# A change to a kernel

A Trainium2 kernel in Tile. Each change is traced through the code before it is run; then its result is given, and at the end why.

## The inputs

From the reference program:

~~~python
D_MODEL = 1024
BATCH = 1
SEQ = 512
DEPTH = 2
GRID_W = 64
CTX_LEN = 256
D_A = D_MODEL // 2
D_B = D_MODEL // 2
HEAD_B = 64
H_B = D_B // HEAD_B
R_W = 64
R_A = 64
R_G = 128
N_GROUPS = 4
EXP_PER_GROUP = 8
N_EXPERTS = N_GROUPS * EXP_PER_GROUP
TOP_K = 2
D_FF_EXPERT = D_MODEL // 2
MOE_BLOCK = 128
NORM_EPS = 1e-6
GN_EPS = 64e-5
RW_COLS = 3 * D_B + 2 * R_W + 2 * R_A + R_G
RW_START = 3 * D_A
N_IN = RW_START + RW_COLS + 2 * D_MODEL
IN_SPLITS = (D_A, 2 * D_A, RW_START, RW_START + RW_COLS, RW_START + RW_COLS + D_MODEL)
RW_SPLITS = (D_B, 2 * D_B, 3 * D_B, 3 * D_B + R_W, 3 * D_B + 2 * R_W,
             3 * D_B + 2 * R_W + R_A, 3 * D_B + 2 * R_W + 2 * R_A)
kernel_name = "hybrid_conv_rwkv7_hmoe_diffusion_trunk"
_drawn_inputs = setup_inputs
def setup_inputs(seed: int = 0) -> dict:
    key = jax.random.key(seed)
    ks = iter(jax.random.split(key, 40))
    nrm = lambda shape, s: jax.random.normal(next(ks), shape, jnp.float32) * s
    L, D = DEPTH, D_MODEL
    return {
        "x": nrm((BATCH, SEQ, D), 1.0),
        "c": nrm((BATCH, D), 1.0),
        "ctx": nrm((BATCH, CTX_LEN, D), 1.0),
        "c_ctx": nrm((D,), 1.0),
        "w_mod": nrm((L, D, 6 * D), 0.5 * D ** -0.5),
        "b_mod": nrm((L, 6 * D), 0.02),
        "norm1_g": 1.0 + nrm((L, D), 0.02),
        "norm2_g": 1.0 + nrm((L, D), 0.02),
        "w_in": nrm((L, D, N_IN), D ** -0.5),
        "shift_mu": jax.random.uniform(next(ks), (L, RW_COLS), jnp.float32),
        "conv_w": nrm((L, 3, D_A), 3 ** -0.5),
        "w_up": nrm((L, 2, R_W, D_B), 0.1 * R_W ** -0.5),
        "w0": jax.random.uniform(next(ks), (L, 2, D_B), jnp.float32, -6.5, -1.5),
        "a_up": nrm((L, 2, R_A, D_B), 0.5 * R_A ** -0.5),
        "a0": nrm((L, 2, D_B), 0.1),
        "g_up": nrm((L, R_G, D_B), R_G ** -0.5),
        "k_k": 0.85 + nrm((L, D_B), 0.02),
        "k_a": 1.0 + nrm((L, D_B), 0.02),
        "r_k": nrm((L, H_B, HEAD_B), 0.1),
        "lnx_g": 1.0 + nrm((L, D_B), 0.02),
        "lnx_b": nrm((L, D_B), 0.02),
        "w_a_out": nrm((L, D_A, D), D_A ** -0.5),
        "w_b_out": nrm((L, D_B, D), D_B ** -0.5),
        "w_o": nrm((L, D, D), D ** -0.5),
        "router_g": nrm((L, D, N_GROUPS), D ** -0.5),
        "router_g_b": nrm((L, N_GROUPS), 0.01),
        "router_e": nrm((L, D, N_EXPERTS), D ** -0.5),
        "router_e_b": nrm((L, N_EXPERTS), 0.01),
        "exp_w1": nrm((L, N_EXPERTS, D, D_FF_EXPERT), D ** -0.5),
        "exp_w3": nrm((L, N_EXPERTS, D, D_FF_EXPERT), D ** -0.5),
        "exp_w2": nrm((L, N_EXPERTS, D_FF_EXPERT, D), D_FF_EXPERT ** -0.5),
        "final_g": 1.0 + nrm((D,), 0.02),
    }
def setup_inputs(seed=0):
    import zlib
    import numpy as np
    out = dict(_drawn_inputs(seed))
    spreads = {}
    factors = {'norm1_g': 3.615,
     'norm2_g': 8.482,
     'w_up': 28.773,
     'a0': 7.18,
     'k_k': 161.63,
     'k_a': 5.924,
     'lnx_g': 64.0,
     'lnx_b': 64.0,
     'router_g_b': 20.767,
     'router_e_b': 34.147,
     'final_g': 23.624}
    for name, (base, spread) in spreads.items():
        noise = np.random.default_rng([zlib.crc32(name.encode()), seed]).standard_normal(out[name].shape)
        drawn = base * np.exp(spread * noise) if base else spread * noise
        out[name] = jnp.asarray(drawn.astype(out[name].dtype))
    for name, factor in factors.items():
        out[name] = (out[name] * factor).astype(out[name].dtype)
    return out
~~~

## The kernel

This version passes the check below. Parts that the changes do not touch are left out, as marked.

~~~python
import math
from contextlib import ExitStack
import numpy as np
import concourse.bass as bass
import concourse.tile as tile
from concourse import mybir
F32 = mybir.dt.float32
F32R = mybir.dt.float32r
BF = mybir.dt.bfloat16
I32 = mybir.dt.int32
AF = mybir.ActivationFunctionType
ALU = mybir.AluOpType
AX = mybir.AxisListType
PSUM = bass.MemoryType.PSUM
P = 128
D = 1024
KT = 8
NC_ = 256
NL = 512
T = NC_ + NL
C = 64
NCK = T // C
CCK = NC_ // C
RD = (0, 2)
BO, UP, NO, GA, SC = 7, (0, 2, 4, 6), 5, 1, (4, 6)
NH = 2
# ... lines 27 to 33 stand in the diff
PAUSE = ((2,), (1, 3))
RUN = ((0, 3), (0, 1, 2))
MAN = lambda E: {E.SP, E.PE}
HOLD = (2, 2)
TAIL = 1.0
FILL = (0.75, 0.75)
H = 6
NE = 32
SETS = ((0, 1), (2, 3), (7, 8), (6, 9), (5, 10), (4, 11))
CAP = 64
# ... lines 44 to 49 stand in the diff
PV = {}
_o = 0
for _n, _w in (("n1", 8), ("n2", 8), ("bmod", 48), ("mu", 15), ("cw", 12), ("w0", 8), ("a0", 8),
               ("k_k", 4), ("k_a", 4), ("r_k", 4), ("lng", 4), ("lnb", 4)):
    PV[_n] = slice(_o, _o + _w)
# ... lines 55 to 58 left out
for _n, _w in (("ident", 128), ("mask", 128), ("bones", 128), ("bmean", 128), ("ones", 128), ("ii", 64), ("tri", 128),
               ("i64", 64), ("sel", 2), ("i8", 8), ("i4", 4), ("i24", 24), ("i64k", 12), ("tok", 6)):
    CO[_n] = slice(_o, _o + _w)
    _o += _w
NCO = _o
def constants():
# ... lines 65 to 67 left out
    c[:, CO["ident"]] = p == q
    s = p % C
    t = q % C
    c[:, CO["mask"]] = np.where(q < C, s < t, s <= t)
    c[:, CO["bones"]] = (p // 64) == (q // 64)
    c[:, CO["bmean"]] = ((p // 64) == (q // 64)) * (-1.0 / 64)
    c[:, CO["ones"]] = 1.0
# ... lines 75 to 84 left out
    m[:, :T] = (np.arange(T) % C) != 0
    m[:, T:] = np.eye(32, dtype=np.float32).reshape(1, 1024)
    return c, m
def rap(ap, off, dims):
    return bass.AP(tensor=ap.tensor, offset=ap.offset + off, ap=[list(ap.ap[0])] + [list(d) for d in dims])
def pieces(t, d):
    a = t[:]
    if d == 0:
        return [(0, NCK, rap(a, 0, [[C, NCK], [1, C]]))]
    return [(0, CCK, rap(a, NC_ - 1, [[-C, CCK], [-1, C]])),
            (CCK, NCK, rap(a, T - 1, [[-C, NCK - CCK], [-1, C]]))]
class Trunk:
# ... lines 97 to 100 left out
    def sb(self, pool, shape, name, dtype=F32, bufs=None, tag=None):
        kw = {} if bufs is None else {"bufs": bufs}
        return pool.tile(shape, dtype, name=name, tag=tag or name, **kw)
    def psum(self, tag, shape=None, bufs=1):
        return self.pp.tile(shape or [P, NL], F32, name=tag, tag=tag, bufs=bufs)
    def build(self):
        nc, tc, t = self.nc, self.tc, self.t
        with ExitStack() as es:
            cp = es.enter_context(tc.tile_pool(name="cp", bufs=1))
            self.cp = cp
            self.dram = es.enter_context(tc.tile_pool(name="dr", bufs=1, space=bass.MemoryType.DRAM))
# ... lines 112 to 119 left out
            for i, v in enumerate((1e-6, 1e-12, 64e-5, 0.0)):
                nc.vector.memset(self.eps[:, i:i + 1], v)
            nc.scalar.activation(th, cv, AF.Tanh, scale=0.5)
# ... lines 123 to 125 left out
            self.wp = es.enter_context(tc.tile_pool(name="wp", bufs=2, side="left", reuse_waits="tile"))
            self.L = []
            for l in range(2):
                d = {"pv": self.sb(cp, [P, NPV], f"pv{l}"), "mod": self.sb(cp, [P, 48, 2], f"mod{l}"),
                     "am1": self.sb(cp, [P, KT, 2], f"am1{l}"), "am2": self.sb(cp, [P, KT, 2], f"am2{l}"),
                     "g1h": self.sb(cp, [P, KT, 2], f"g1h{l}")}
# ... lines 132 to 138 stand in the diff
    def zero_rows(self, pool):
        nc = self.nc
        z = self.sb(pool, [P, 128], "zrow")
        nc.gpsimd.memset(z, 0.0)
        v = self.bufY[NE * CAP:].rearrange("(p r) d -> p (r d)", p=P)
        n = v.shape[1]
        for i in range(0, n, 1024):
            nc.sync.dma_start(v[:, i:i + 1024].rearrange("p (a d) -> p a d", d=128),
                              rap(z[:], 0, [[0, 8], [1, 128]]))
            yield
    def layer(self, l):
# ... lines 150 to 152 left out
        self.full = not self.last
        self.sl = slice(0 if self.full else NC_, T)
        self.segs = [slice(NC_, T), slice(0, NC_)] if self.full else [slice(NC_, T)]
        self.c0 = 0 if self.full else CCK
# ... lines 157 to 159 left out
        dr = self.dram
# ... lines 161 to 173 left out
        if self.stop == "mix":
            nc.sync.dma_start(t["dbg"], self.xm)
        else:
            self.moe()
            if self.stop == "x1":
                nc.sync.dma_start(t["dbg"], self.xm)
        if self.stop == "mix":
# ... lines 181 to 183 left out
            self.mp.release()
            self.rp.release()
# ... lines 186 to 188 left out
    def weights(self, src):
        w = self.wp.tile([P, 512], F32, name="wr", tag="wr", bufs=3)
        self.nc.sync.dma_start(w, src)
        wh = self.wp.tile([P, 512], F32R, name="wh", tag="wh", bufs=2)
        wl = self.wp.tile([P, 512], F32R, name="wl", tag="wl", bufs=2)
        self.split(wh, wl, w)
        return wh, wl
# ... lines 196 to 199 left out
    def mod_products(self, ps, w, h, n):
        for i in range(n):
            kt = h + i
            self.nc.tensor.matmul(ps[32 * (kt % 4):32 * (kt % 4) + 32, :], self.sc[:, kt, :], w[:, i, :],
                                  start=kt < 4, stop=kt >= KT - 4)
    def mod_rows(self, ps, pool, bufs):
        row = self.sb(pool, [P, 512], "mrow", bufs=bufs)
        self.nc.scalar.activation(row, ps, AF.Copy)
        return row
    def mod_sums(self, l, g, ns, row, tag, bufs):
        ps = self.psum(tag, [P, 4, 2], bufs)
        for m in range(4):
            self.nc.tensor.matmul(ps[:, m, :], row[:, m * P:(m + 1) * P], self.k["sel"], start=True, stop=True)
        self.mod_store(l, g, ns, ps)
    def modulate(self, l, g, pool, loads=()):
        ps = self.psum("pd", bufs=3)
        for h in (0, 4):
            self.mod_products(ps, self.mod_load(l, g, h, 4, pool, 6), h, 4)
            yield
        for src, dst in loads:
            self.nc.sync.dma_start(dst, src)
        self.mod_sums(l, g, 2, self.mod_rows(ps, pool, 2), "pc", 2)
    def mod_store(self, l, g, ns, ps):
        nc, d = self.nc, self.L[l]
        b = d["pv"][:, PV["bmod"]][:, 4 * g:4 * g + 4].unsqueeze(2).to_broadcast([P, 4, ns])
        nc.vector.tensor_tensor(d["mod"][:, 4 * g:4 * g + 4, :ns], ps[:, :, :ns], b, op=ALU.add)
        def scale(g, n, out):
            m = slice(4 * (g % 2), 4 * (g % 2) + 4)
            nc.vector.scalar_tensor_tensor(out[:, m, :ns], d["mod"][:, 4 * g:4 * g + 4, :ns], 1.0,
                                           d["pv"][:, PV[n]][:, m].unsqueeze(2).to_broadcast([P, 4, ns]),
                                           op0=ALU.add, op1=ALU.mult)
        if g in (2, 3):
            scale(g, "n1", d["am1"])
        if g in (4, 5):
            m = slice(4 * (g % 2), 4 * (g % 2) + 4)
# ... lines 235 to 239 left out
        nc.scalar.activation(out, ps, AF.Ln, bias=self.eps[:, eps:eps + 1], scale=scale)
        nc.scalar.activation(out, out, AF.Exp, scale=-0.5)
    def rs_cols(self, pool, ps, n, scale, eps, name, wide=1):
        V = self.nc.vector
        v = self.sb(pool, [P, n], name + "v")
        g = self.sb(pool, [P, n], name + "g", I32)
        z = self.sb(pool, [P, n], name + "z")
        r = self.sb(pool, [P, n, wide], name + "r")
        V.tensor_scalar(v, ps, scale, eps, op0=ALU.mult, op1=ALU.add)
        V.tensor_scalar(g, v[:].bitcast(I32), -0.5, 1597463007.0, op0=ALU.mult, op1=ALU.add)
        y = g[:].bitcast(F32)
        for i in range(3):
            V.tensor_tensor(z, y, y, op=ALU.mult)
            V.scalar_tensor_tensor(z, z, -0.5, v, op0=ALU.mult, op1=ALU.mult)
            if i < 2:
                V.scalar_tensor_tensor(y, z, 1.5, y, op0=ALU.add, op1=ALU.mult)
        V.scalar_tensor_tensor(r, z[:].unsqueeze(2).to_broadcast([P, n, wide]), 1.5,
                               y.unsqueeze(2).to_broadcast([P, n, wide]), op0=ALU.add, op1=ALU.mult)
        return r
    def spread(self, out, col):
        self.nc.tensor.matmul(out, col.to_broadcast([P, P]), self.k["ident"], start=True, stop=True)
    def split(self, hi, lo, src):
        self.nc.scalar.activation(hi, src, AF.Copy)
        self.nc.vector.tensor_tensor(lo, src, hi, op=ALU.subtract)
    def dense_parts(self, src, hh, hl, nk, ctx=True, apart=False, tag="pd"):
# ... lines 265 to 269 left out
        W = {}
        for group in [[o] for o in outs] if apart else [outs]:
            for kt in range(nk):
# ... lines 273 to 275 left out
                wh, wl = W[kt // 4 * 4]
# ... lines 277 to 301 left out
    def startup(self):
        nc, tc, k, V = self.nc, self.tc, self.k, self.nc.vector
        with tc.tile_pool(name="np", bufs=1, side=self.B, reuse_waits="tile") as np_:
            x = self.sb(np_, [P, KT, T], "xin")
            segs = (slice(NC_, T), slice(0, NC_))
# ... lines 307 to 314 left out
            def shifted(kts):
                for kt in kts:
                    h = self.sb(np_, [P, T], "nh", bufs=NH)
                    for s, q in enumerate(segs):
                        nc.scalar.activation(h[:, q], x[:, kt, q], AF.Identity, bias=self.mod[:, kt, s:s + 1],
                                             scale=self.am1[:, kt, s:s + 1])
                    self.split(self.hh[:, kt, :], self.hl[:, kt, :], h)
            with tc.high_priority(offset=10000), tc.manual_schedule(engines=MAN(E)):
# ... lines 323 to 333 left out
                    nc.tensor.matmul(ps[:, i:i + 1], acc[:, i * P:(i + 1) * P], k["ones"][:, :1], start=True, stop=True)
# ... lines 335 to 337 left out
                rows = [self.psum("pA", bufs=2)[:, :s.stop - s.start] for s in segs]
# ... lines 339 to 352 left out
    def stage_dense(self):
        nc, tc, t, l, pv, full, sl = self.nc, self.tc, self.t, self.l, self.pv, self.full, self.sl
# ... lines 355 to 360 left out
        dp = self.dp = tc.alloc_tile_pool(name=f"dp{l}", bufs=1, side=self.B, reuse_waits="tile")
# ... lines 362 to 371 left out
        V = nc.vector
# ... lines 373 to 408 left out
                sq = self.sb(dp, [P, T], "t0", bufs=3)
# ... lines 410 to 453 left out
        for _ in range(PRE[l]):
            next(self.filler)
        for _ in self.bonus:
# ... lines 457 to 459 left out
    def shift(self, i, c, out, ctx=True, sides={}):
# ... lines 461 to 465 left out
        segs = self.w_in(i, ctx, sides)
# ... lines 467 to 478 left out
        V = nc.vector
# ... lines 480 to 487 left out
        bon = self.sb(self.dp, [P, T], "t0", bufs=3)
# ... lines 489 to 494 left out
    def prep(self, p, kx, kk, v, r, th_, ta_):
        nc, full, pool = self.nc, self.full, self.dp
        V = nc.vector
# ... lines 498 to 502 left out
        for d in range(2):
            th, ta = th_[d], ta_[d]
            KB = self.sb(pool, [P, NCK, 2, C], "KB")
            RR = self.sb(pool, [P, NCK, 2, C], "RR", bufs=2)
# ... lines 507 to 516 left out
            m = self.sb(pool, [P, T], "t0", bufs=3)
            nc.scalar.activation(m, ta, AF.Identity, scale=self.kav[:, 0, p:p + 1], bias=self.kav[:, 1, p:p + 1])
            V.tensor_tensor(m, m, kx, op=ALU.mult)
            b = self.sb(pool, [P, T], "t0", bufs=3)
# ... lines 521 to 547 left out
    def fillers(self, fp, mods):
# ... lines 549 to 555 left out
        loaded, rows, done = [], [], []
# ... lines 557 to 577 left out
        for j in range(4):
            i0 = 15 + 3 * j
# ... lines 580 to 632 left out
    def stage_scan(self):
        nc, tc, t, l = self.nc, self.tc, self.t, self.l
        fp = self.fp
        self.sp = tc.alloc_tile_pool(name=f"sp{l}", bufs=1, side=self.B, reuse_waits="tile")
# ... lines 637 to 695 left out
    def loads(self, a, i, tag):
        nc, sp = self.nc, self.sp
        bufs = 2
        if tag == "i" and IP[self.l]:
            sp = self.fp
        KB = self.sb(sp, [P, 2, 2, P], "KB" + tag, bufs=bufs)
        nc.sync.dma_start(KB, self.dKB[a][:, i])
        RR = self.sb(sp, [P, 2, 2, P], "RR" + tag, bufs=bufs)
        nc.sync.dma_start(RR, self.dRR[a][:, i])
        return KB, RR
    def inverses(self, a, gi):
# ... lines 707 to 712 left out
        for i in range(H):
            AM = self.sb(sp, [P, 2, 2, 2, P], "AM", bufs=AMB[l])
            AMs.append(AM)
            KB, RR = self.loads(a, gi * H + i, "i")
# ... lines 717 to 726 left out
            for q, (d, b) in enumerate(quad):
                rows = slice(32 * q, 32 * q + 32)
# ... lines 729 to 748 left out
        for q, (d, b) in enumerate(quad):
            rows = slice(32 * q, 32 * q + 32)
# ... lines 751 to 755 left out
        for j in range(0, NU, N2):
# ... lines 757 to 765 left out
            for d in range(2):
                qb = slice(96 - 64 * d, 128 - 64 * d)
                nc.scalar.activation(Yb[qb], ps[qb, :N2, :], AF.Copy)
            yield 2
            for u in range(N2):
                for d in range(2):
                    qa = slice(64 - 64 * d, 96 - 64 * d)
                    qb = slice(96 - 64 * d, 128 - 64 * d)
                    nc.tensor.matmul(ps2[qa, u, :], Yb[qb, u, :], Rc[qb, j + u, :], start=True, stop=True)
            for d in range(2):
                qa = slice(64 - 64 * d, 96 - 64 * d)
                nc.scalar.activation(Rf[qa, j:j + N2, 32:64], ps2[qa, :N2, :], AF.Copy)
            yield 1
        self.inv = AMs, Rf
    def chunk(self, a, i):
        nc, sp, k = self.nc, self.sp, self.k
        KB, RR = self.loads(a, i, "s")
        if i:
            nc.gpsimd.tensor_tensor(RR, RR, self.PC[:, 2 * a:2 * a + 2, :, i - 1:i].to_broadcast([P, 2, 2, P]),
# ... lines 785 to 790 left out
        ps = self.psum("pA", [P, 2, P], 2)
        for pr in range(2):
            nc.tensor.transpose(ps[:, pr, :], vfb[:, pr], k["ident"])
        nc.scalar.activation(VU[0:64, 0], ps[0:64], AF.Copy)
        nc.scalar.activation(VU[64:128, 1], ps[64:128], AF.Copy)
        yield 1
        KTr = None
        if i < NCK - 1:
            ps = self.psum("py", [P, 2, 2, P])
            for pr in range(2):
                for d in range(2):
                    nc.tensor.transpose(ps[:, pr, d, :], KB[:, pr, d], k["ident"])
            KTr = self.sb(sp, [P, 2, 2, P], "KTr", bufs=2)
            nc.scalar.activation(KTr, ps, AF.Copy)
            yield 1
        self.ch = RR, VU, KTr
    def step(self, a, i, AMs, Rf, RR, VU, KTr, nxt):
        nc, sp, k = self.nc, self.sp, self.k
        hq = [slice(h * 64, h * 64 + 64) for h in range(2)]
# ... lines 810 to 817 left out
        S = self.St[a, i % 2]
        if 0 < i < NCK - 1:
            S0 = self.sb(sp, [P, 2, 2, C], "S0", bufs=2)
            for q in hq:
                nc.gpsimd.tensor_tensor(S0[q], S[q, :, :, q],
                                        self.PC[q, 2 * a:2 * a + 2, :, i - 1:i].to_broadcast([C, 2, 2, C]), op=ALU.mult)
        ps = self.psum("pc", [P, 2, P], 2)
        for pr in prs:
            for d in range(2):
                ur = slice(64 - 64 * d, 128 - 64 * d)
                if i:
                    nc.tensor.matmul(ps[ur, pr], RR[:, pr, d, :C], S[:, pr, d, :], start=True, stop=False)
            for h, q in enumerate(hq):
                for d in range(2):
                    ur = slice(64 - 64 * d, 128 - 64 * d)
                    nc.tensor.matmul(ps[ur, pr, q], AM[:, d, pr, h, :C], VU[:, d, pr, q], start=i == 0,
                                     stop=i == 0 or h == 1)
        W = self.sb(sp, [P, 2, P], "W")
        nc.scalar.activation(W, ps, AF.Copy)
        yield 2
        ps = self.psum("pc", [P, 2, P], 2)
        for pr in prs:
            for h, q in enumerate(hq):
                for d in range(2):
                    ur = slice(64 - 64 * d, 128 - 64 * d)
                    nc.tensor.matmul(ps[ur, pr, q], Rf[ur, ui + 2 * pr + h, :], W[ur, pr, q], start=True, stop=True)
        nc.vector.tensor_copy(VU[64:128, 0], ps[64:128])
        nc.scalar.activation(VU[0:64, 1], ps[0:64], AF.Copy)
        yield 2
        if i < NCK - 1:
            ps = self.psum("pc", [P, 2, 2, C], 2)
            for pr in prs:
                for d in range(2):
                    for h, q in enumerate(hq):
                        nc.tensor.matmul(ps[q, pr, d, :], KTr[:, pr, d, q], VU[:, d, pr, q], start=True, stop=True)
            Sn = self.St[a, (i + 1) % 2]
            for q in hq:
# ... lines 855 to 858 left out
            yield 1
        yield from nxt
        if i >= self.c0:
            ps = self.psum("py", [P, 2, 2, C])
# ... lines 863 to 869 stand in the diff
            yf = Y[:, :, i * C:(i + 1) * C]
            yr = rap(Y[:], m * C + C - 1, [[T, 2], [-1, C]])
            for y, q in ((yf, ps[:, :, 0, :]), (yr, ps[:, :, 1, :])):
                if i < m:
                    nc.scalar.activation(y, q, AF.Copy)
                else:
                    nc.vector.tensor_tensor(y, y, q, op=ALU.add)
        yield 2
    def readout(self, a, c):
        nc, sp, pv, k = self.nc, self.sp, self.pv, self.k
        V = nc.vector
# ... lines 881 to 884 left out
        y = rap(self.Yt[a][:], c[0] * C, [[T, 2], [(c[1] - c[0]) * C, 2], [1, C]])
        ps = self.psum("pA", [P, 2, P], 2)
# ... lines 887 to 891 left out
        yield RD[0]
        ps = self.psum("pA", [P, 2, 2], 2)
        for pr in range(2):
            nc.tensor.matmul(ps[:, pr, :], sq[:, pr, :], k["bones"][:, 0:P:C], start=True, stop=True)
        r = self.rs_cols(sp, ps[:].rearrange("p a b -> p (a b)"), 4, 1.0 / C, 64e-5, "y", C)
        yield RD[1]
        ps = self.psum("pA", [P, 2, P], 2)
        for pr in range(2):
            nc.tensor.matmul(ps[:, pr, :], r[:, 2 * pr:2 * pr + 2].rearrange("p h t -> p (h t)"), k["ident"],
                             start=True, stop=True)
        V.tensor_tensor(yc, yc, ps, op=ALU.mult)
        for pr in range(2):
            p = 2 * a + pr
            V.scalar_tensor_tensor(yc[:, pr, :], yc[:, pr, :], pv[:, PV["lng"]][:, p:p + 1], bg[:, pr, 0, :],
                                   op0=ALU.mult, op1=ALU.add)
            V.scalar_tensor_tensor(yc[:, pr, :], yc[:, pr, :], pv[:, PV["lnb"]][:, p:p + 1], bg[:, pr, 1, :],
                                   op0=ALU.add, op1=ALU.mult)
            d = self.dyb[p][:, c[0] * C:c[0] * C + C]
            nc.sync.dma_start(rap(d, 0, [[(c[1] - c[0]) * C, 2], [1, C]]), two(yc[:])[:, pr])
    def stage_out(self):
        nc, tc, t, l, sl, full, k = self.nc, self.tc, self.t, self.l, self.sl, self.full, self.k
        V = nc.vector
        self.xp = tc.alloc_tile_pool(name=f"xp{l}", bufs=1, side=self.A)
        x = self.xm = self.sb(self.xp, [P, KT, T], "xm")
        self.mp = tc.alloc_tile_pool(name=f"mp{l}", bufs=1, side=self.A, reuse_waits="tile")
        self.t0 = lo = self.sl.start
        nt = self.nt = (T - lo) // P
        rp = self.rp = tc.alloc_tile_pool(name=f"rp{l}", bufs=1, side=self.B)
# ... lines 920 to 942 left out
        lgp = self.psum("py", [P, nt, 36])
        for m in range(8):
# ... lines 945 to 950 left out
            nc.scalar.activation(sq[:, sl], x[:, m, sl], AF.Square)
            if m:
                V.tensor_tensor(acc[:, sl], acc[:, sl], sq[:, sl], op=ALU.add)
            for i in range(nt):
# ... lines 955 to 960 stand in the diff
            nc.tensor.matmul(ps[:, i:i + 1], acc[:, lo + i * P:lo + i * P + P], k["ones"][:, :1], start=True, stop=True)
# ... lines 962 to 968 stand in the diff
            i = slice(0, 2) if s else slice(nt - 4, nt)
            V.tensor_tensor(lg[:, i, :], lg[:, i, :], self.lgc[:, s:s + 1, :].to_broadcast([P, i.stop - i.start, 36]),
                            op=ALU.add)
    def seg(self, i):
        return 1 if self.t0 + i * P < NC_ else 0
    def route_consts(self):
        nc, t, l, rp, k = self.nc, self.t, self.l, self.rp, self.k
        V, G = nc.vector, nc.gpsimd
        ns = 2 if self.full else 1
        rt = self.sb(rp, [P, KT, 36], "rt")
        nc.sync.dma_start(rt, t["router"][l])
        rb = self.sb(rp, [P, 36], "rb")
        nc.sync.dma_start(rb, t["rbias"][l].to_broadcast([P, 36]))
        self.tri = self.sb(rp, [P, P], "trib", BF)
        V.tensor_copy(self.tri, k["tri"])
        self.one = self.sb(rp, [P, P], "oneb", BF)
# ... lines 985 to 992 stand in the diff
            rts = self.sb(rp, [P, KT, 36], "rts")
            V.tensor_tensor(rts, rt, shift.to_broadcast([P, KT, 36]), op=ALU.mult)
            ps = self.psum("pc", [P, 36], 2)
# ... lines 996 to 1009 stand in the diff
        i = self.wn
        self.wn += 1
        er, ez, ex = RING[self.l]
        i %= er + ez + ex
        pool, tag, bufs = ((self.ep, "er", er) if i < er else (self.ep2, "ez", ez) if i < er + ez else
                           (self.bp, "ex", ex))
# ... lines 1016 to 1018 left out
    def prefetch(self, n, queue=None):
        t, l = self.t, self.l
        if self.stop != "mix":
            for i in range(self.wn, self.wn + n):
                w, g = ("w1", "w3", "w2")[i % 6 // 2], i % 2
                self.ahead.append(self.expert_weights(t[w][l, i // 6], g * (2 if w == "w2" else 4),
                                                      D if w == "w2" else 512, queue))
    def moe(self):
# ... lines 1027 to 1030 left out
        self.bp = tc.alloc_tile_pool(name=f"bp{l}", bufs=1, side=self.B, reuse_waits="tile")
        self.gathered = []
        with tc.manual_schedule(engines={mybir.EngineType.Pool}):
            for e in range(2):
                self.gathered.append(self.gather(self.slot[:, e:e + 1]))
        self.prefetch(RING[l][2])
        for e in range(NE):
            self.block(self.slot[:, e:e + 1], self.bufY[e * CAP:(e + 1) * CAP, :],
# ... lines 1039 to 1041 left out
        n = 1 if self.full else 0
        for i in range(n):
            e = nc.values_load(self.ovt[0:1, i:i + 1], engines=[mybir.EngineType.SP], min_val=0, max_val=NE - 1)
            self.block(self.slot_over[:, i:i + 1], self.bufY[(NE + i) * CAP:(NE + i + 1) * CAP, :],
                       *self.chosen(e))
        self.overflow(n)
        self.bp.release()
        self.ep2.release()
        self.ep.release()
        self.combine()
        self.pp.release()
        self.mp.release()
    def route(self):
        e = mybir.EngineType
# ... lines 1056 to 1086 stand in the diff
            return ap.to_broadcast([P] + shape)
        def first(vals, m, iota, n, name):
            eq = s_([nt, n], name + "q")
            V.tensor_tensor(eq, vals, bc(m.unsqueeze(2), [nt, n]), op=ALU.is_equal)
            V.scalar_tensor_tensor(eq, eq, -100.0, bc(iota.unsqueeze(1), [nt, n]), op0=ALU.mult, op1=ALU.add)
            ix = s_([nt], name + "i")
            V.tensor_reduce(ix, eq, axis=AX.X, op=ALU.min)
            V.tensor_scalar(ix, ix, 100.0, None, op0=ALU.add)
            oh = s_([nt, n], name + "o")
            V.tensor_tensor(oh, bc(iota.unsqueeze(1), [nt, n]), bc(ix.unsqueeze(2), [nt, n]), op=ALU.is_equal)
            return ix, oh
# ... lines 1098 to 1105 stand in the diff
                        op=ALU.mult)
        le = s_([nt, 8], "le")
        V.reduce_sum(le, pr.rearrange("p t g e -> p t e g"), axis=AX.X)
        em = s_([nt], "em")
        V.reduce_max(em, le, axis=AX.X)
        V.tensor_tensor(le, le, bc(em.unsqueeze(2), [nt, 8]), op=ALU.subtract)
        nc.scalar.activation(le, le, AF.Exp)
        ge = self.gexp = self.sb(mp, [P, nt, 4], "ge")
# ... lines 1114 to 1121 stand in the diff
        ex = self.sb(mp, [P, 2, nt], "ex")
        for j in range(2):
            m = s_([nt], f"m{j}")
            V.reduce_max(m, le, axis=AX.X)
            ix, oh = first(le, m, k["i8"], 8, f"t{j}")
# ... lines 1127 to 1133 left out
        ps = self.psum("pd", [P, nt + 1, NE], 3)
        for i in range(nt + 1):
            for s in range(min(i, nt)):
                nc.tensor.matmul(ps[:, i, :], self.one, M[:, s, :], start=s == 0, stop=s == nt - 1)
            if i < nt:
# ... lines 1139 to 1146 stand in the diff
        V.reduce_sum(pos, tmp, axis=AX.X)
        pt = self.psum("pd", [CAP, NE], 3)
        Q = s_([2, nt, CAP], "Q")
        for j in range(2):
            V.tensor_tensor(Q[:, j], bc(k["i64"].unsqueeze(1), [nt, CAP]), bc(pos[:, j].unsqueeze(2), [nt, CAP]),
# ... lines 1152 to 1154 left out
        count = self.sb(mp, [P, NE], "count")
        V.tensor_copy(count, ps[:, nt, :])
        self.slot = self.sb(mp, [CAP, NE], "slot", I32)
        V.tensor_copy(self.slot, pt)
        self.places = count, pos, oh2, ex
    def route_rest(self):
        nt, mp, k, V = self.nt, self.mp, self.k, self.nc.vector
        count, pos, oh2, ex = self.places
        def s_(shape, name, dtype=F32):
            return self.sb(mp, [P] + shape, name, dtype)
        def w_(shape, tag):
            n = {"yo": D, "hs": 512}[tag]
# ... lines 1167 to 1173 stand in the diff
            return ap.to_broadcast([P] + shape)
        cmp_ = w_([NE, 12], "hs")
        V.tensor_tensor(cmp_, bc(count[:].unsqueeze(2), [NE, 12]), bc(k["i64k"].unsqueeze(1), [NE, 12]), op=ALU.is_gt)
        nov = s_([NE], "nov")
        V.reduce_sum(nov, cmp_, axis=AX.X)
        ic = s_([NE], "ic")
        V.tensor_tensor_scan(ic, data0=k["ones"][:, :NE], data1=nov, initial=0.0, op0=ALU.mult, op1=ALU.add)
        V.tensor_tensor(nov, ic, nov, op=ALU.subtract)
        ge = w_([2 * nt, 12], "hs")
# ... lines 1183 to 1185 left out
        V.reduce_sum(nb, ge, axis=AX.X)
        q = s_([2 * nt], "q")
        V.scalar_tensor_tensor(q, nb, -float(CAP), p2, op0=ALU.mult, op1=ALU.add)
        tmp = w_([2 * nt, NE], "hs")
        V.tensor_tensor(tmp, oh2[:].rearrange("p j t e -> p (j t) e"), bc(nov[:].unsqueeze(1), [2 * nt, NE]), op=ALU.mult)
        bs = s_([2 * nt], "bs")
        V.reduce_sum(bs, tmp, axis=AX.X)
        V.tensor_tensor(bs, bs, nb, op=ALU.add)
        V.scalar_tensor_tensor(bs, bs, float(NE - 1), x2, op0=ALU.add, op1=ALU.subtract)
        V.scalar_tensor_tensor(bs, nb, 1.0, bs, op0=ALU.is_ge, op1=ALU.mult)
        V.tensor_tensor(bs, bs, x2, op=ALU.add)
        self.rows = s_([nt, 2], "rows", I32)
        V.scalar_tensor_tensor(self.rows[:].rearrange("p t j -> p j t"), bs[:].rearrange("p (j t) -> p j t", j=2),
                               float(CAP), q[:].rearrange("p (j t) -> p j t", j=2), op0=ALU.mult, op1=ALU.add)
        V.tensor_scalar(bs, bs, -float(NE), None, op0=ALU.add)
        B = w_([2 * nt, NOV], "hs")
# ... lines 1202 to 1205 left out
        Q = w_([2 * nt, CAP], "yo")
        V.tensor_tensor(Q, bc(k["i64"].unsqueeze(1), [2 * nt, CAP]), bc(q[:].unsqueeze(2), [2 * nt, CAP]), op=ALU.is_equal)
        ps = self.psum("pd", bufs=3)[:CAP, :NOV]
        for i in range(2 * nt):
            self.nc.tensor.matmul(ps, Q[:, i, :], B[:, i, :], start=i == 0, stop=i == 2 * nt - 1)
        self.slot_over = self.sb(mp, [CAP, NOV], "slotv", I32)
        V.tensor_copy(self.slot_over, ps)
        pg = s_([nt], "pg")
        V.reduce_sum(pg, self.gexp, axis=AX.X)
        V.reciprocal(pg, pg)
        den = s_([nt], "den")
        V.reduce_sum(den, self.gates, axis=AX.X)
        V.reciprocal(den, den)
        V.tensor_tensor(den, den, pg, op=ALU.mult)
        V.tensor_tensor(self.gates, self.gates, bc(den.unsqueeze(2), [nt, 2]), op=ALU.mult)
        cmp2 = w_([NOV, NE], "yo")
        V.tensor_tensor(cmp2, bc(ic.unsqueeze(1), [NOV, NE]), bc(k["i24"].unsqueeze(2), [NOV, NE]), op=ALU.is_le)
        ove = s_([NOV], "ove")
        V.reduce_sum(ove, cmp2, axis=AX.X)
# ... lines 1225 to 1238 stand in the diff
        xs = self.sb(self.bp, [P, KT, CAP], "xs", bufs=2)
        nc.scalar.activation(xs, ps, AF.Copy)
        def mm(out, a, src, nk, n):
            step = 2048 // n
            for g in range(0, nk, step):
                w = self.ahead.pop(0) if self.ahead else self.expert_weights(src, g, n)
                for i in range(0, step, 2):
                    for c in range(0, n, 512):
                        for h in range(2):
                            kt = g + i + h
                            nc.tensor.matmul(out[h * CAP:(h + 1) * CAP, c:c + 512], a[:, kt, :],
                                             w[:, i + h, c:c + 512], start=kt < 2, stop=kt >= nk - 2)
        pt = self.psum("pt", [P, 2, 4, CAP])
# ... lines 1252 to 1258 stand in the diff
                nc.scalar.activation(hs, ps, AF.Copy)
            for c in range(4):
                nc.tensor.matmul(pt[:, i, c, :], hs[:, c * P:(c + 1) * P], k["ii"], start=True, stop=True)
        hid = self.sb(self.bp, [P, 4, CAP], "hid", bufs=2)
        nc.scalar.activation(hid, pt[:, 0], AF.Silu)
        nc.vector.tensor_tensor(hid, hid, pt[:, 1], op=ALU.mult)
        py = self.psum("py", [P, D])
        mm(py, hid, w2, 4, D)
        yo = self.sb(self.bp, [P, D], "yo", bufs=2)[:CAP, :]
        nc.scalar.activation(yo, py[CAP:], AF.Copy)
        nc.vector.tensor_tensor(yo, py[:CAP], yo, op=ALU.add)
        nc.gpsimd.dma_start(ydst, yo)
    def chosen(self, e):
        t, l = self.t, self.l
        return [t[n][l, bass.ds(e, 1)].rearrange("a p k n -> p (a k) n") for n in ("w1", "w3", "w2")]
    def overflow(self, n0):
        nc, tc = self.nc, self.tc
        n = nc.values_load(self.ovt[0:1, NOV:NOV + 1], min_val=n0, max_val=NOV)
        with tc.For_i(n0, n, 1) as i:
            e = nc.values_load(self.ovt[0:1, bass.ds(i, 1)], engines=[mybir.EngineType.SP], min_val=0, max_val=NE - 1)
            r = i * CAP + NE * CAP
            slot = self.sb(self.mp, [CAP, 1], "slot1", I32, bufs=1)
            nc.sync.dma_start(slot, self.slot_over[:, bass.ds(i, 1)])
            self.block(slot[:], self.bufY[bass.ds(r, CAP), :], *self.chosen(e))
    def combine(self):
        nc, tc, t, l, k = self.nc, self.tc, self.t, self.l, self.k
        V = nc.vector
        x, lo = self.xm, self.t0
        if not self.last:
            self.normed(self.B)
            self.x_dram = self.dram.tile([P, KT, T], F32, name="x1")
        with tc.tile_pool(name="co", bufs=1, side=self.B, reuse_waits="tile") as cp:
            fg = self.sb(cp, [P, KT], "fg")
            nc.sync.dma_start(fg, t["fg"])
            W = 2 * P
            for i0 in (2, 4, 0)[:self.nt // 2] if self.full else (0, 2):
                tok = slice(lo + i0 * P, lo + i0 * P + W)
                s = self.seg(i0)
                sq = self.sb(cp, [P, KT, W], "sq")
                pn = self.psum("px", [P, 2], 2)
                for i in (i0, i0 + 1):
                    y = []
                    for j in range(2):
                        g = self.sb(cp, [P, D], f"cy{j}", bufs=4)
                        nc.gpsimd.indirect_dma_start(
                            out=g[:], out_offset=None, in_=self.bufY[:],
                            in_offset=bass.IndirectOffsetOnAxis(ap=self.rows[:, i, j:j + 1], axis=0))
                        y.append(g)
                    dg = self.sb(cp, [P, 2, P], "dg", bufs=2)
                    for j in range(2):
                        V.tensor_scalar(dg[:, j, :], k["ident"], self.gates[:, i, j:j + 1], None, op0=ALU.mult)
                    tk = slice(lo + i * P, lo + i * P + P)
                    for g in range(2):
                        ps = self.psum("pd", [P, 4, P], bufs=3)
                        for c in range(4):
                            q = slice((4 * g + c) * P, (4 * g + c + 1) * P)
                            for j in range(2):
                                nc.tensor.matmul(ps[:, c, :], y[j][:, q], dg[:, j, :], start=j == 0, stop=j == 1)
                        for c in range(4):
                            q = 4 * g + c
                            V.scalar_tensor_tensor(x[:, q, tk], ps[:, c, :], self.mod[:, 40 + q, s:s + 1],
                                                   x[:, q, tk], op0=ALU.mult, op1=ALU.add)
                    u = slice((i - i0) * P, (i - i0 + 1) * P)
                    nc.scalar.activation(sq[:, :, u], x[:, :, tk], AF.Square)
                    for q in range(KT):
                        nc.tensor.matmul(pn[:, i - i0:i - i0 + 1], sq[:, q, u], k["ones"][:, :1],
                                         start=q == 0, stop=q == KT - 1)
                r = self.rs_cols(cp, pn, 2, 1.0 / D, 1e-6, "c")
                ps = self.psum("px", [P, W], 2)
# ... lines 1328 to 1330 left out
                if self.last:
                    for q in range(KT):
                        V.scalar_tensor_tensor(o[:, q, :], x[:, q, tok], fg[:, q:q + 1], ps, op0=ALU.mult, op1=ALU.mult)
                    nc.sync.dma_start(t["out"][:, :, i0 * P:i0 * P + W], o)
# ... lines 1335 to 1337 left out
                for q in range(KT):
                    b = n["mod"][:, q, s:s + 1]
                    V.scalar_tensor_tensor(o[:, q, :], x[:, q, tok], n["am1"][:, q, s:s + 1], ps, op0=ALU.mult, op1=ALU.mult)
                    nc.scalar.activation(self.hh[:, q, tok], o[:, q, :], AF.Identity, bias=b)
                    V.scalar_tensor_tensor(self.hl[:, q, tok], o[:, q, :], b, self.hh[:, q, tok],
                                           op0=ALU.add, op1=ALU.subtract)
# ... lines 1344 to 1393 left out
~~~

## The check

Each version is built for the chip and then run in the instruction-level simulator with its race detector on. The run must end, and the outputs must be finite and agree with the reference within bounds. A version can fail by a data race, a semaphore race, a deadlock, NaN or inf, wrong values, a read of memory that it has not written, or a refusal by the build. The simulator fills memory that was never written with NaN and refuses most reads of bytes that still belong to an earlier tile. Tile gives a tile its slot at its first write; tiles of one tag take their slots in the order in which the code first writes them, while other ready work may be reordered; a deadlock over slots is found when the kernel is built.

## Change 1, to the kernel above

~~~diff
--- before.py
+++ after.py
@@ -27,7 +27,6 @@
 RING = ((5, 8, 3), (5, 8, 3))
 AMB = (10, 10)
 IP = (0, 1)
-HRV = (1, 0)
 PRE = (12, 18)
 FIRST = (8, 4)
 CH = (30, 30)
@@ -44,6 +43,7 @@
 NOV = 24
 DEC = math.exp(-0.5) / 2.0
 NEG = -1.0e30
+DW = D + 16
 W_IN_ORDER = ([24, 25, 26] + [b + p for p in range(4) for b in (12, 16, 20)]
               + [b + j for j in range(4) for b in (4, 8, 0)]
               + [b + m for m in range(8) for b in (27, 35)])
@@ -132,7 +132,7 @@
                 self.L.append(d)
             self.x_dram = t["x"]
             self.x_sb = None
-            self.h2 = self.dram.tile([T, D], F32, name="h2rows")
+            self.h2 = self.dram.tile([T, DW], F32, name="h2rows")
             self.bufY = self.dram.tile([(NE + NOV) * CAP, D], F32, name="bufY")
             for l in range(self.layers):
                 self.layer(l)
@@ -863,7 +863,8 @@
             for pr in prs:
                 for d in range(2):
                     if i:
-                        nc.tensor.matmul(ps[:, pr, d, :], S[:, pr, d, :], RR[:, pr, d, C:], start=True, stop=False)
+                        for q in hq:
+                            nc.tensor.matmul(ps[q, pr, d, :], S[:, pr, d, q], RR[:, pr, d, C:], start=True, stop=False)
                     for h, q in enumerate(hq):
                         nc.tensor.matmul(ps[q, pr, d, :], VU[:, d, pr, q], AM[:, d, pr, h, C:], start=i == 0, stop=True)
             m = CCK - 1 - i if i < CCK else NCK - 1 + CCK - i
@@ -955,6 +956,7 @@
                 tok = slice(lo + i * P, lo + i * P + P)
                 nc.tensor.matmul(lgp[:, i, :], x[:, m, tok], self.rta[:, self.seg(i), m, :],
                                  start=m == 0 and i == 0, stop=m == 7 and i == nt - 1)
+            self.rows_out(op, m)
         yq.release()
         ps = self.psum("pc", [P, nt], 2)
         for i in range(nt):
@@ -962,7 +964,8 @@
         op.release()
         self.ep2 = tc.alloc_tile_pool(name=f"ez{l}", bufs=1, side=self.A, reuse_waits="tile")
         self.prefetch(RING[l][1])
-        r = self.r2 = self.rs_cols(rp, ps, nt, 1.0 / D, 1e-6, "m")
+        r = self.rs_cols(rp, ps, nt, 1.0 / D, 1e-6, "m")
+        nc.scalar.dma_start(self.h2[:nt * P, :].rearrange("(i p) d -> p i d", p=P)[:, :, D:D + 1], r)
         lg = self.lg = self.sb(rp, [P, nt, 36], "lg")
         V.tensor_tensor(lg, lgp, r[:].to_broadcast([P, nt, 36]), op=ALU.mult)
         for s in range(2 if full else 1):
@@ -985,8 +988,11 @@
         V.tensor_copy(self.one, k["ones"])
         self.rta = self.sb(rp, [P, ns, KT, 36], "rta")
         self.lgc = self.sb(rp, [P, ns, 36], "lgc")
-        self.dA = self.sb(rp, [P, ns, KT, P], "dA")
-        self.srow = self.sb(rp, [P, ns, D], "srow")
+        self.srow = self.sb(self.mp, [CAP, ns, D], "srow")
+        sh = self.sb(rp, [P, ns, KT], "sh")
+        V.tensor_copy(sh[:, 0], self.mod[:, 24:32, 0])
+        if ns > 1:
+            V.tensor_tensor(sh[:, 1], self.mod[:, 24:32, 1], self.mod[:, 24:32, 0], op=ALU.subtract)
         for s in range(ns):
             shift = self.mod[:, 24:32, s:s + 1]
             V.tensor_tensor(self.rta[:, s], rt, self.am2[:, :, s:s + 1].to_broadcast([P, KT, 36]), op=ALU.mult)
@@ -996,14 +1002,12 @@
             for kt in range(KT):
                 nc.tensor.matmul(ps, k["ones"], rts[:, kt, :], start=kt == 0, stop=kt == KT - 1)
             V.tensor_tensor(self.lgc[:, s, :], ps, rb, op=ALU.add)
-            for kt in range(KT):
-                G.tensor_scalar(self.dA[:, s, kt, :], k["ident"], self.am2[:, kt, s:s + 1], None, op0=ALU.mult)
             for g in range(2):
                 ds = self.sb(rp, [P, 4, P], "ds")
-                ps = self.psum("pc", [P, 4, P], 2)
+                ps = self.psum("pc", [CAP, 4, P], 2)
                 for c in range(4):
-                    G.tensor_scalar(ds[:, c, :], k["ident"], self.mod[:, 24 + 4 * g + c, s:s + 1], None, op0=ALU.mult)
-                    nc.tensor.matmul(ps[:, c, :], k["ones"], ds[:, c, :], start=True, stop=True)
+                    G.tensor_scalar(ds[:, c, :], k["ident"], sh[:, s, 4 * g + c:4 * g + c + 1], None, op0=ALU.mult)
+                    nc.tensor.matmul(ps[:, c, :], k["ones"][:, :CAP], ds[:, c, :], start=True, stop=True)
                 nc.scalar.activation(self.srow[:, s, 512 * g:512 * g + 512], ps[:].rearrange("p a b -> p (a b)"), AF.Copy)
     def expert_weights(self, src, g, n, queue=None):
         step = 2048 // n
@@ -1056,31 +1060,23 @@
         with self.tc.manual_schedule(engines={e.DVE, e.Activation, e.Pool}):
             self.route_ordered()
         self.rp.release()
-    def rows_out(self):
-        nc, rp, lo, x = self.nc, self.rp, self.t0, self.xm
-        for i in range(self.nt):
-            s = self.seg(i)
-            hr = self.sb(rp, [P, D], "hr", bufs=4)
-            for g in range(2):
-                ps = self.psum("pA" if g else "pc", [P, 4, P], 2)
-                for c in range(4):
-                    nc.tensor.matmul(ps[:, c, :], x[:, 4 * g + c, lo + i * P:lo + (i + 1) * P],
-                                     self.dA[:, s, 4 * g + c, :], start=True, stop=True)
-                q, rows = slice(512 * g, 512 * g + 512), ps[:].rearrange("p a b -> p (a b)")
-                if i >= self.nt - HRV[self.l]:
-                    nc.vector.scalar_tensor_tensor(hr[:, q], rows, self.r2[:, i], self.srow[:, s, q],
-                                                   op0=ALU.mult, op1=ALU.add)
-                else:
-                    nc.scalar.activation(hr[:, q], rows, AF.Copy, scale=self.r2[:, i])
-            if i < self.nt - HRV[self.l]:
-                nc.gpsimd.tensor_tensor(hr, hr, self.srow[:, s, :], op=ALU.add)
-            nc.sync.dma_start(self.h2[i * P:(i + 1) * P, :], hr)
-            yield
+    def rows_out(self, pool, m):
+        nc, nt, lo = self.nc, self.nt, self.t0
+        xa = self.sb(pool, [P, T], "xa", bufs=2)
+        for s, q in enumerate(self.segs):
+            nc.scalar.activation(xa[:, q], self.xm[:, m, q], AF.Copy, scale=self.am2[:, m, s:s + 1])
+        hr = self.sb(pool, [P, nt, P], "hr", bufs=2)
+        for i0 in range(0, nt, 4):
+            n = min(4, nt - i0)
+            ps = self.psum("pA", [P, 4, P], 2)
+            for i in range(i0, i0 + n):
+                nc.tensor.transpose(ps[:, i - i0, :], xa[:, lo + i * P:lo + i * P + P], self.k["ident"])
+            nc.scalar.activation(hr[:, i0:i0 + n], ps[:, :n], AF.Copy)
+        nc.scalar.dma_start(self.h2[:nt * P, :].rearrange("(i p) d -> p i d", p=P)[:, :, m * P:m * P + P], hr)
     def route_ordered(self):
         nc, tc, t, l, k, mp, rp = self.nc, self.tc, self.t, self.l, self.k, self.mp, self.rp
         nt, lo, x, lg = self.nt, self.t0, self.xm, self.lg
         V = nc.vector
-        hr = self.rows_out()
         def s_(shape, name, dtype=F32):
             return self.sb(rp, [P] + shape, name, dtype)
         def bc(ap, shape):
@@ -1098,8 +1094,6 @@
         G = lg[:, :, 0:4]
         gm = s_([nt], "gm")
         V.reduce_max(gm, G, axis=AX.X)
-        next(hr)
-        next(hr)
         gi, goh = first(G, gm, k["i4"], 4, "g")
         pr = s_([nt, 4, 8], "pr")
         V.tensor_tensor(pr, lg[:, :, 4:].rearrange("p t (g e) -> p t g e", g=4), bc(goh.unsqueeze(3), [nt, 4, 8]),
@@ -1114,8 +1108,6 @@
         V.tensor_tensor(ge, G, bc(gm.unsqueeze(2), [nt, 4]), op=ALU.subtract)
         nc.scalar.activation(ge, ge, AF.Exp)
         nc.scalar.activation(s_([1], "silu"), self.eps[:, 0:1], AF.Silu)
-        for _ in range(nt - 2 - HRV[l]):
-            next(hr)
         self.gates = self.sb(mp, [P, nt, 2], "gates")
         M = s_([nt, NE], "M", BF)
         oh2 = self.sb(mp, [P, 2, nt, NE], "oh2")
@@ -1139,8 +1131,6 @@
                 nc.tensor.matmul(ps[:, i, :], self.tri, M[:, i, :], start=i == 0, stop=True)
         B = s_([2, nt, NE], "B")
         V.tensor_tensor(B, oh2, bc(k["tok"][:, :nt].unsqueeze(1).unsqueeze(3), [2, nt, NE]), op=ALU.mult)
-        for _ in hr:
-            pass
         tmp = s_([2, nt, NE], "rtmp")
         V.tensor_tensor(tmp, oh2, bc(ps[:, :nt, :].unsqueeze(1), [2, nt, NE]), op=ALU.mult)
         pos = self.sb(mp, [P, 2, nt], "pos")
@@ -1167,7 +1157,7 @@
             z = 1
             for d in shape:
                 z *= d
-            return rap(self.sb(self.bp, [P, n], tag, bufs=2)[:], 0,
+            return rap(self.hs()[:] if tag == "hs" else self.sb(self.bp, [P, n], tag, bufs=2)[:], 0,
                        [[z // shape[0], shape[0]]] + ([[z // shape[0] // shape[1], shape[1]]] if len(shape) > 2 else [])
                        + [[1, shape[-1]]])
         def bc(ap, shape):
@@ -1225,14 +1215,23 @@
         self.ovt = self.sb(mp, [P, NOV + 1], "ovt", I32)
         V.tensor_scalar(self.ovt[:, :NOV], ove, float(NE - 1), None, op0=ALU.min)
         V.tensor_scalar(self.ovt[:, NOV:], ic[:, NE - 1:NE], 1.0 if self.full else 0.0, None, op0=ALU.max)
+    def hs(self):
+        return self.sb(self.wp, [P, 512], "hs", bufs=2, tag="wh")
     def gather(self, slot):
-        xe = self.sb(self.bp, [CAP, D], "xe", bufs=2)
+        xe = self.sb(self.bp, [CAP, DW], "xe", bufs=2)
         self.nc.gpsimd.indirect_dma_start(out=xe[:], out_offset=None, in_=self.h2[:],
                                           in_offset=bass.IndirectOffsetOnAxis(ap=slot, axis=0))
         return xe
     def block(self, slot, ydst, w1, w3, w2):
         nc, k = self.nc, self.k
+        V = nc.vector
         xe = self.gathered.pop(0) if self.gathered else self.gather(slot)
+        xr = xe[:, :D]
+        V.scalar_tensor_tensor(xr, xr, xe[:, D:D + 1], self.srow[:, 0], op0=ALU.mult, op1=ALU.add)
+        if self.full:
+            c = self.sb(self.bp, [CAP, 1], "isc", bufs=2)
+            V.tensor_scalar(c, slot, float(NC_), None, op0=ALU.is_lt)
+            V.scalar_tensor_tensor(xr, self.srow[:, 1], c, xr, op0=ALU.mult, op1=ALU.add)
         ps = self.psum("px", [P, KT, CAP], 2)
         for kt in range(KT):
             nc.tensor.transpose(ps[:, kt, :], xe[:, kt * P:(kt + 1) * P], k["ident"][:CAP, :CAP])
@@ -1252,7 +1251,7 @@
         for i, w in enumerate((w1, w3)):
             ps = self.psum("pd", bufs=3)
             mm(ps, xs, w, KT, 512)
-            hs = self.sb(self.bp, [P, 512], "hs", bufs=2)
+            hs = self.hs()
             if i:
                 nc.vector.tensor_copy(hs, ps)
             else:
~~~

### Trace

1. The hunks in order.
- `HRV` is removed. `DW = D + 16` = 1040 is added.
- DRAM tile `h2rows` goes from `[768, 1024]` to `[768, 1040]`.
- `step`: the `start=True` matmul into PSUM tag `py` is split into two, one per half `q`.
- `stage_out`: `self.rows_out(op, m)` is called inside `for m in range(8)`. A new DMA writes `r` to `h2[..., D:D + 1]`.
- `route_consts`: `dA` is dropped, `srow` moves to pool `mp` as `[64, ns, 1024]`, `sh` `[128, ns, 8]` is new, and the `pc` tile becomes `[64, 4, 128]`.
- `rows_out` is rewritten with tags `xa`, `hr` (pool `op`, 2 bufs) and PSUM `pA`, and writes `h2` columns `m*128:(m+1)*128`.
- Every `next(hr)` is removed from `route_ordered`.
- `hs` tiles move to pool `wp`, tag `wh`.
- `gather`: `xe` becomes `[64, 1040]` and reads whole rows of `h2`.
- `block`: two in-place `scalar_tensor_tensor` on `xr`, and a new tile `isc`.

2. The split matmul in `step`. Does a later `start=True` clear bits that an open group needs? `ps` is `[128, 2, 2, 64]` fp32, 1024 bytes per partition, one bank. The Trainium skill, "PSUM — Partial Sum Buffer", states that a first matmul clears the written-bits of the whole bank on the quadrants it writes, and leaves the data.
- i = 5, pr = 0, d = 0: q = 0:64 starts on quadrants 0-1, and q = 64:128 starts on quadrants 2-3. The sets are disjoint, so neither clears the other.
- The two `VU`/`AM` matmuls then add on columns 0:64 with the bits set.
- d = 1 starts on columns 64:128 and clears the bits of the finished d = 0 group, whose data stays.
- i = 0 skips the split and uses `start=i == 0`. i = 11 runs as i = 5.
- `S[:, pr, d, q]` is `[128, 64]` and `RR[:, pr, d, C:]` is `[128, 64]`, giving `[64, 64]`, which equals `ps[q, pr, d, :]`. All contract over 128 partitions, so they differ by column tile only.
The sums equal the old ones.

3. `route_consts`. `sh[:, 0]` holds the latent shift, and `sh[:, 1]` holds context minus latent. Both are written before `G.tensor_scalar(ds[:, c, :], k["ident"], sh[...])` reads them. `k["ones"][:, :CAP]` against `ds[:, c, :]` gives `[64, 128]`. The four matmuls each carry start and stop, so nothing accumulates. `srow[:, s, 512*g:512*g+512]` is filled for g = 0, 1, which covers all 1024 columns on 64 partitions. `rp` is released at the end of `route`, and `srow` now lives in `mp`, released after `combine`, so `block` reads a live tile.

4. `rows_out` in layer 0: lo = 0, nt = 6, `segs` = 256:768 and 0:256, so all of `xa` is written.
- i0 = 0: n = 4, tokens 0:512. i0 = 4: n = 2, and only `ps[:, :2]` is read.
- Layer 1: lo = 256, nt = 4, `segs` = 256:768 only. The reads run from 256:384 to 640:768, inside the written part.
- The segment index s = 0 is latent in both `segs` and `seg(i)`, matching `am2[:, m, s]`.
- `pA` tiles are `[128, 4, 128]` fp32, 2048 bytes, one bank, written by TensorE and read by ScalarE, both legal.
- Any other use of `pA` inside the m loop would be in the lines left out (920 to 950).
The printed reads all land on written bytes.

5. Who writes each column of `h2`? The `rows_out` DMA writes `[:, :, m * P:m * P + P]`: m = 0 gives 0:128, m = 4 gives 512:640, m = 7 gives 896:1024. The `r` DMA writes `[:, :, D:D + 1]`, column 1024 alone. The source `r` is `[128, nt, 1]` and matches the `p i d` view. It moves 128 × 6 = 768 runs of 4 bytes, 48 per engine over 16 engines, far below the limit of 65,535 per engine in the Trainium skill, "DMA: Bandwidth & Descriptors". `zero_rows` touches `bufY` only. The tile is allocated in `build` as `h2rows`, and the diff, which adds the 16 columns, adds no other writer. Columns 1025 to 1039, 60 bytes per row, are never written.

6. Does anything read those columns? `gather` has `out=xe[:]` of shape `[64, 1040]` and `in_=self.h2[:]`, with the offset on axis 0. Each index fetches a full row of 1040 elements, 4160 bytes. The first calls are in `moe` of layer 0: `for e in range(2): self.gathered.append(self.gather(self.slot[:, e:e + 1]))`. For e = 0 and any slot value, the row read includes bytes 4100 to 4159, which no instruction wrote. This holds on every schedule and for every input. It is a read of never-written DRAM, and the check lists such a read as a failure.

7. Where does the fill go? Never-written memory holds NaN, so `xe[:, 1025:1040]` would receive NaN if the copy is tolerated. The consumers are `xr = xe[:, :D]`, `xe[:, D:D + 1]` and `xe[:, kt * P:(kt + 1) * P]` for kt = 0..7, ending at column 1024. None reaches column 1025, so the NaN stops in `xe` and enters no arithmetic. The fault is the gather's read itself. The Trainium skill does not say how the simulator reports a DMA that carries such bytes.

8. Row coverage in layer 1. Only rows 0:512 are rewritten. `B` uses `k["tok"][:, :nt]` with nt = 4, so slots index those rows. The values of `tok` are left out. Rows 512:768 hold layer 0 data in columns 0:1025, so they add no fault beyond step 6.

9. The arithmetic in `block`. The old row was r·(x·am2) + shift of the segment. The new one is `xr * xe[:, D:D+1] + srow[:, 0]`, then `srow[:, 1] * c + xr`. In layer 0, c = 1 for slot < 256, the context rows since lo = 0, giving latent + (context − latent). In layer 1 `self.full` is false and the second term is skipped. All operands sit in SBUF from partition 0 on 64 partitions, so inputs share a quadrant. `slot` is int32 with values below 768, exact after conversion to fp32, and `c` is fp32. Values agree up to rounding.

10. Tag `wh` for `hs`: `[128, 512]` at 4 bytes and `bufs=2`, as in `weights`, but F32 where `wh` is F32R. In `route_rest` the `hs` tiles are `cmp_`, `ge`, `tmp`, `B`. `tmp` takes the slot of `cmp_`, freed after `reduce_sum(nov, cmp_)`. `B` takes the slot of `ge`, freed after `reduce_sum(nb, ge)`. Both frees precede the new write on VectorE, so no slot cycle forms. The same tiles are also written inside the `For_i` of `overflow`; the printed lines do not show a refusal there.

11. Space. Layer 0 adds 8192 bytes in `mp` and 6144 + 6144 in `op`. `rp` loses 8192 + 8192 + 16384, and `bp` loses 4096 and gains 128 plus `isc`. The totals cannot be formed from the printed lines.

12. Removed waits. The old writes of `h2` inside `route_ordered` are gone. `h2` is a pool tile, so Tile tracks the gather against the nine new DMAs, as it tracks `hr` against its DMA.

13. Weighing. Steps 2 to 4 and 9 to 12 close, or rest on unseen totals. Steps 5 and 6 give one fault certain on every schedule: the first gather of layer 0 reads `h2` columns 1025:1040, which nothing writes. The NaN fill reaches no output, so a report as NaN on the way ranks second, and silent tolerance of the copy remains possible. The forecast is a failure by a read of unwritten memory at that gather.

Verdict before the run: it reads memory that it has not written, or goes out of bounds (chance of passing: 33 in 100).

### Result

The version produced NaN or inf.

~~~text
NonfiniteError: h2rows_87 has 960 nan elements, 1.4423076923076923% of the runs that the gather moves
~~~

## Trying a fix

Steps 5 to 7 found this fault. The gather of 64 rows reads 1040 columns of `h2rows_87`, and columns 1025 to 1039 have no writer: 64 × 15 = 960 NaN elements, 1.4423% of 66,560. The `r` DMA has to fill `D:DW`, keeping the padded row.

~~~diff
--- before.py
+++ after.py
@@ -965,8 +965,8 @@
         self.ep2 = tc.alloc_tile_pool(name=f"ez{l}", bufs=1, side=self.A, reuse_waits="tile")
         self.prefetch(RING[l][1])
-        r = self.rs_cols(rp, ps, nt, 1.0 / D, 1e-6, "m")
-        nc.scalar.dma_start(self.h2[:nt * P, :].rearrange("(i p) d -> p i d", p=P)[:, :, D:D + 1], r)
+        r = self.rs_cols(rp, ps, nt, 1.0 / D, 1e-6, "m", DW - D)
+        nc.scalar.dma_start(self.h2[:nt * P, :].rearrange("(i p) d -> p i d", p=P)[:, :, D:DW], r)
         lg = self.lg = self.sb(rp, [P, nt, 36], "lg")
-        V.tensor_tensor(lg, lgp, r[:].to_broadcast([P, nt, 36]), op=ALU.mult)
+        V.tensor_tensor(lg, lgp, r[:, :, 0:1].to_broadcast([P, nt, 36]), op=ALU.mult)
         for s in range(2 if full else 1):
             i = slice(0, 2) if s else slice(nt - 4, nt)
~~~

`rs_cols` already widens its result in `readout`; with width 16 it gives `[128, nt, 16]`, which matches `h2[..., D:DW]`. With the eight blocks of `rows_out`, every gathered column is then written with finite data, and `lg` still multiplies by one value per token. `r` grows from 24 to 384 bytes per partition in layer 0, while `rp` lost 32,768. What remains is a value or race fault in `block` or in the shared `wh` slots that the stop at the gather hid. Chance of passing: 85 in 100.

The patched version passed the check.

The patched version passed, so writing `D:DW` ends the non-finite stop, and the run showed no later fault in `block` or in the shared `wh` slots; it was not run on a chip. The patch cures the unwritten read, adds no order and keeps the 1040-column row. It costs only `rp` space and 15 further copies of `r` per row. No printed instruction uses those copies, so the patch changes no computed value: it gives the padding a writer, which this check needs. The other hunks were not tested alone.

## Why change 1 failed

The deciding rule comes from the message, read with the code of `block`: a gather whose source runs contain NaN stops the run as non-finite, whether or not those columns are used later. Before the change `gather` read `[CAP, D]` rows, and `rows_out` wrote all `D` columns of them. `block` reads `xe` no further than column 1024, so on a chip the stale bytes would enter no result (not run).

The trace in hindsight. The fault was found, but the named failure was not the one reported. Steps 5 and 6 found the 15 unwritten columns and the gather that reads them. Step 7 followed the NaN fill into `xe[:, 1025:1040]` and left the reporting open; step 13 then guessed. Its forecast of "a failure by a read of unwritten memory" names the right cause but the wrong report: the run stopped with `NonfiniteError`, the report ranked second, and the copy was not tolerated silently. Steps 4, 8 and 11 rested on left-out lines, and step 10 on unseen builder behaviour in `For_i`; the patched version keeps those lines and passes, which settles them for the simulator. No second fault was named, and none showed.

To carry over. When a DRAM tile is padded and an indirect gather fetches whole rows, list the writer of every column, padding included. In this simulator the unwritten columns were reported as NaN at the gather, although no later instruction reads them.
